# A change to a kernel

A Trainium2 kernel in raw Bass. Each change is traced through the code before it is run; then its result is given, and at the end why.

## The inputs

From the reference program:

~~~python
D_MODEL = 1024
BATCH = 1
SEQ = 512
DEPTH = 1
CHUNK = 64
N_META = 16
D_MIX = D_MODEL
HEAD_DIM = 64
LRU_WIDTH = D_MIX // 4
LRU_HEADS = LRU_WIDTH // HEAD_DIM
CONV_A = 4
LRU_C = 8.0
FOX_WIDTH = D_MIX // 2
FOX_HEADS = FOX_WIDTH // HEAD_DIM
Q_BLOCK = 128
RWKV_WIDTH = D_MIX - LRU_WIDTH - FOX_WIDTH
RWKV_HEADS = RWKV_WIDTH // HEAD_DIM
W_RANK = 64
A_RANK = 64
G_RANK = 128
V_RANK = 32
GN_EPS = 64e-5
A_COLS = 2 * LRU_WIDTH
B_COLS = 3 * FOX_WIDTH + FOX_HEADS
C_COLS = 3 * RWKV_WIDTH + W_RANK + A_RANK + G_RANK
D_IN = A_COLS + B_COLS + C_COLS
C_SPLITS = (RWKV_WIDTH, 2 * RWKV_WIDTH, 3 * RWKV_WIDTH, 3 * RWKV_WIDTH + W_RANK, 3 * RWKV_WIDTH + W_RANK + A_RANK)
D_FF = 2816
CONV_F = 3
EPS = 1e-6
DEPTH_2 = 2
GRID_W = 64
CTX_LEN = 256
A_Q_HEADS = 8
A_KV_HEADS = 2
A_GROUP = A_Q_HEADS // A_KV_HEADS
A_WINDOW = 128
A_BLOCK = 128
B_HEADS = 4
NA_ROWS = 8
NA_COLS = 16
C_CHANNELS = 256
C_CONV_WIDTH = 31
A_Q_W = A_Q_HEADS * HEAD_DIM
A_KV_W = A_KV_HEADS * HEAD_DIM
def setup_inputs(seed=0):
    out = dict(first_inputs(seed))
    for name, value in second_inputs(seed + 1).items():
        if name != "x":
            out[name + "_2"] = value
    return out
def setup_inputs(seed=0):
    import zlib
    import numpy as np
    out = dict(_drawn_inputs(seed))
    spreads = {}
    factors = {'lru_gate_a_b': 29.652,
     'lru_gate_x_b': 8.0,
     'rwkv_w_up': 8.0,
     'rwkv_ln_b': 5.088,
     'ctx_2': 7.267,
     'c_ctx_2': 2.995,
     'b_mod_2': 8.0,
     'a_sink_2': 42.024,
     'nat_bias_2': 64.0,
     'conv_b_2': 8.0,
     'conv_ln_g_2': 22.104,
     'conv_ln_b_2': 53.144}
    for name, (base, spread) in spreads.items():
        noise = np.random.default_rng([zlib.crc32(name.encode()), seed]).standard_normal(out[name].shape)
        drawn = base * np.exp(spread * noise) if base else spread * noise
        out[name] = jnp.asarray(drawn.astype(out[name].dtype))
    for name, factor in factors.items():
        out[name] = (out[name] * factor).astype(out[name].dtype)
    return out
~~~

## The kernel

This version passes the check below. Parts that the changes do not touch are left out, as marked.

~~~python
from contextlib import ExitStack
import numpy as np
import concourse.bass as bass
from concourse import mybir
F32 = mybir.dt.float32
ALU = mybir.AluOpType
ACT = mybir.ActivationFunctionType
AX = mybir.AxisListType
P = 128
D = 1024
KD = D // P
SEQ = 512
# ... lines 13 to 34 left out
NTL = SEQ // P
# ... lines 36 to 39 left out
N_EXP = 16
# ... lines 41 to 133 left out
        self.sem, self.base = sem, 0
    def of(self, n):
        return self.base + n
# ... lines 137 to 140 left out
        self.eng, self.sem, self.n = eng, sem, 0
# ... lines 142 to 159 left out
        self.before, self.turn = [], []
# ... lines 161 to 289 left out
    for src, n, at, which in tiles:
# ... lines 291 to 296 left out
        bank, c, n, at, which = todo[i]
# ... lines 298 to 353 left out
        S = [k.psf[:, 2 * BANK * h:2 * BANK * (h + 1)] for h in range(2)]
# ... lines 355 to 590 left out
def delta_rule(k, hT, OT):
# ... lines 592 to 594 left out
    with ExitStack() as ctx:
        sb = k.alloc(ctx)
        G = sb("G", [P, 2, T1])
# ... lines 598 to 1872 left out
def experts(k, sb, l, mod, ntq, moe, u, uT):
# ... lines 1874 to 1876 left out
    PAIRS = N_EXP // 2
    C = int(ntq > NTL)
    PARTS = 1 + C
    G = C
    LEAD = 1 + G
    N_SC = 2 * NTL + 4 * C
    GB, UB, CG, CU, MISC = 0, 2, 4, 5, 6
    aff = sb("aff", [P, NT2, N_EXP])
    pos = sb("pos", [P, NT2, N_EXP])
    xsL = sb("xsL", [P, KD, 2, CAP_L])
    choL = sb("choL", [P, NTL, 2, CAP_L])
    gatL = sb("gatL", [P, NTL, 2, CAP_L])
    gtL = sb("gtL", [P, 2, NTL, P])
    hidL = sb("hidL", [P, FF])
    htL = sb("htL", [P, KD, P])
    yeL = sb("yeL", [P, D])
    if C:
        xsC = sb("xsC", [P, KD, 2, CAP_C])
        choC = sb("choC", [P, 2, 2, CAP_C])
        gatC = sb("gatC", [P, 2, 2, 2, CAP_C])
        gtC = sb("gtC", [P, 2, 2, P])
        hidC = sb("hidC", [P, BANK])
        htC = sb("htC", [P, KD // 2, P])
        yeC = sb("yeC", [P, BANK])
    if G:
        rows = sb("rows", [P, 2, D])
        index = sb("index", [P, 2], mybir.dt.int32)
    with ExitStack() as ctx:
        route(k, k.alloc(ctx), uT, aff, pos, ntq, moe)
    sg = k.sig
    used, choice, listed, indexed, fetched = (sg[n] for n in ("used", "choice", "listed", "indexed", "fetched"))
    xs_turned, xs_, gatd, gtr, gts = (sg[n] for n in ("xs_turned", "xs", "gatd", "gtr", "gts"))
    silu, hid, htr, hts, yes, scat, added = (sg[n] for n in ("silu", "hid", "htr", "hts", "yes", "scat", "added"))
    chunks = [[stream.take() for _ in range(PAIR_CHUNKS)] for _ in range(PAIRS)]
    with nc.Block() as block:
        @block.tensor
        def _(pe):
            def list_slots(n):
                pe.wait_ge(choice.sem, choice.of(n + 1))
                for t in range(NTL):
                    pe.matmul(ps[:, MISC + 1, 256:257], choL[:, t, :, :].rearrange("p a s -> p (a s)"), c("token")[:, t:t + 1],
                              start=t == 0, stop=t == NTL - 1, skip_group_check=True)
                for t in range(2):
                    mm = pe.matmul(ps[0:HD, MISC + 1, 257:258], choC[:, t, :, :].rearrange("p a s -> p (a s)"),
                                   c("token")[:, NTL + t:NTL + t + 1], start=t == 0, stop=t == 1, skip_group_check=True)
                mm.then_inc(listed.sem, 1)
            def turn_rows(n):
                pe.wait_ge(fetched.sem, fetched.of(32 * (n + 1)))
                for ch in range(KD):
                    mm = pe.transpose(psf[:, UB * BANK + ch * P:UB * BANK + (ch + 1) * P], rows[:, 0, ch * P:(ch + 1) * P],
                                      c("ident"))
                mm.then_inc(xs_turned.sem, 1)
                for ch in range(KD):
                    mm = pe.transpose(ps[:, CU, ch * HD:(ch + 1) * HD], rows[0:HD, 1, ch * P:(ch + 1) * P],
                                      c("ident")[0:HD, 0:HD])
                mm.then_inc(xs_turned.sem, 1)
            def gather(n):
                pe.wait_ge(choice.sem, choice.of(n + 1))
                for ch in range(KD):
                    for t in range(NTL):
                        mm = pe.matmul(psf[:, UB * BANK + ch * P:UB * BANK + (ch + 1) * P], u[:, t, ch * P:(ch + 1) * P],
                                       choL[:, t, :, :].rearrange("p a s -> p (a s)"), start=t == 0, stop=t == NTL - 1,
                                       skip_group_check=True)
                mm.then_inc(xs_turned.sem, 1)
                if C:
                    for ch in range(KD):
                        for t in range(2):
                            mm = pe.matmul(ps[:, CU, ch * HD:(ch + 1) * HD], u[:, NTL + t, ch * P:(ch + 1) * P],
                                           choC[:, t, :, :].rearrange("p a s -> p (a s)"), start=t == 0, stop=t == 1,
                                           skip_group_check=True)
                    mm.then_inc(xs_turned.sem, 1)
            def matrix(n, m, bank, cbank, lhsL, lhsC):
                for kk in range(KD):
                    j = 8 * m + kk
                    stream.wait(pe, chunks[n][j])
                    w = stream.slot(chunks[n][j]).rearrange("p (h a c) -> p h a c", h=2, a=2)
                    for half in range(2):
                        for par in range(2):
                            mm = pe.matmul(ps[HD * par:HD * par + HD, bank + half, :], lhsL(kk, par), w[:, half, par, :],
                                           start=kk == 0, stop=kk == KD - 1, skip_group_check=True)
                    for half in range(2 * C):
                        for par in range(2):
                            q = HD * half + CAP_C * par
                            mm = pe.matmul(ps[q:q + CAP_C, cbank, :], lhsC(kk, par), w[:, half, par, :], start=kk == 0,
                                           stop=kk == KD - 1, skip_group_check=True)
                    mm.then_inc(used.sem, 1)
# ... lines 1963 to 1970 stand in the diff
                    mm = pe.transpose(ps[:, MISC, t * P:(t + 1) * P], gatL[:, t, :, :].rearrange("p a s -> p (a s)"), c("ident"))
                for t in range(2 * C):
                    mm = pe.transpose(ps[:, MISC + 1, t * P:(t + 1) * P], gatC[:, t, :, :, :].rearrange("p h a s -> p (h a s)"),
                                      c("ident"))
                mm.then_inc(gtr.sem, 1)
            def turn_hidden(n):
                for part in range(PARTS):
                    pe.wait_ge(hid.sem, hid.of(PARTS * n + part + 1))
                    for c_ in range(KD if part == 0 else KD // 2):
                        bank = GB + c_ // 4 if part == 0 else CG
                        src = (hidL if part == 0 else hidC)[:, c_ * P:(c_ + 1) * P]
                        mm = pe.transpose(ps[:, bank, (c_ % 4) * P:(c_ % 4 + 1) * P], src, c("ident"))
                    mm.then_inc(htr.sem, 1)
            def scatter(n):
                for i in range(N_SC):
# ... lines 1986 to 1992 stand in the diff
                    else:
                        b = slice(HD * half, HD * half + HD)
                        lhsT, rhs = gtC[b, n % 2, t - NTL, :], yeC[b, :]
                    pe.matmul(ps[:, MISC + half, :], lhsT, rhs, start=True, stop=True,
                              skip_group_check=True).then_inc(scat.sem, 1)
            if G:
                list_slots(0)
                pe.wait_ge(indexed.sem, indexed.of(1))
                list_slots(1)
                turn_rows(0)
            else:
                gather(0)
            for n in range(PAIRS):
                xs = (lambda c_, par: xsL[:, c_, par, :], lambda c_, par: xsC[:, c_, par, :])
# ... lines 2007 to 2012 stand in the diff
                if n + 1 < PAIRS:
                    if G:
                        turn_rows(n + 1)
                    else:
                        gather(n + 1)
# ... lines 2018 to 2025 stand in the diff
                matrix(n, 2, UB, CU, lambda c_, par: htL[:, c_, par * HD:(par + 1) * HD],
                       lambda c_, par: htC[:, c_ % 4, HD * (c_ // 4) + CAP_C * par:HD * (c_ // 4) + CAP_C * par + CAP_C])
            pe.wait_ge(yes.sem, yes.of(PARTS * PAIRS))
            scatter(PAIRS - 1)
        @block.vector
        def _(dve):
            steps = k.steps(dve, "v")
            def is_slot(out, table, n, lo, hi, cap):
                t = table[:, lo:hi, 2 * n:2 * n + 2].unsqueeze(3).to_broadcast([P, hi - lo, 2, cap])
                i = c("iota")[:, 0:cap].unsqueeze(1).unsqueeze(1).to_broadcast([P, hi - lo, 2, cap])
                steps.free(dve.tensor_tensor(out, i, t, ALU.is_equal))
            def times_gate(out, n, lo, hi, cap):
                t = aff[:, lo:hi, 2 * n:2 * n + 2].unsqueeze(3).to_broadcast([P, hi - lo, 2, cap])
                steps.free(dve.tensor_tensor(out, out, t, ALU.mult))
            def choose(n):
                if G:
                    if n >= 1:
                        dve.wait_ge(listed.sem, listed.of(n))
                elif n >= 1:
                    dve.wait_ge(xs_turned.sem, xs_turned.of(PARTS * n))
                is_slot(choL[:, :, :, :], pos, n, 0, NTL, CAP_L)
                if C:
                    is_slot(choC[:, :, :, :], pos, n, NTL, NT2, CAP_C)
                steps.tell(choice.sem)
            def gate(n):
                if n >= 1:
                    dve.wait_ge(gtr.sem, gtr.of(n))
                is_slot(gatL[:, :, :, :], pos, n, 0, NTL, CAP_L)
                for half in range(2 * C):
                    is_slot(gatC[:, :, half, :, :], pos, n, NTL, NT2, CAP_C)
                steps.join()
                times_gate(gatL[:, :, :, :], n, 0, NTL, CAP_L)
                for half in range(2 * C):
                    times_gate(gatC[:, :, half, :, :], n, NTL, NT2, CAP_C)
                steps.tell(gatd.sem)
            def take_index(n):
                dve.wait_ge(listed.sem, listed.of(n + 1))
                if n >= 1:
                    dve.wait_ge(fetched.sem, fetched.of(32 * n))
                steps.free(dve.tensor_copy(index[:, 0:1], ps[:, MISC + 1, 256:257]))
                steps.free(dve.tensor_copy(index[0:HD, 1:2], ps[0:HD, MISC + 1, 257:258]))
                steps.tell(indexed.sem)
            def add(n):
                for i in range(N_SC):
                    dve.wait_ge(scat.sem, scat.of(N_SC * n + i + 1))
                    y = moe[:, i // 2, (i % 2) * BANK:(i % 2 + 1) * BANK]
                    dve.tensor_tensor(y, y, ps[:, MISC + i % 2, :], ALU.add).then_inc(added.sem, 1)
            choose(0)
            if G:
                take_index(0)
                choose(1)
                take_index(1)
            for n in range(PAIRS):
# ... lines 2079 to 2084 stand in the diff
                    h, src = (hidL, psf[:, UB * BANK:(UB + 2) * BANK]) if part == 0 else (hidC, ps[:, CU, :])
# ... lines 2086 to 2093 stand in the diff
        def _(act):
            steps = k.steps(act, "s")
            def modulate(n):
                for part in range(PARTS):
                    act.wait_ge(xs_turned.sem, xs_turned.of(PARTS * n + part + 1))
                    for ch in range(KD):
                        dst, m = (xsL, P) if part == 0 else (xsC, HD)
                        at = (UB if part == 0 else CU) * BANK + ch * m
                        steps.free(act.activation(dst[:, ch, :, :].rearrange("p a s -> p (a s)"), psf[:, at:at + m], ACT.Identity,
                                                  scale=mod[:, 4 * KD + ch, part:part + 1], bias=mod[:, 3 * KD + ch, part:part + 1]))
                    steps.tell(xs_.sem)
            modulate(0)
            for n in range(PAIRS):
                act.wait_ge(used.sem, used.of(PAIR_CHUNKS * n + 8))
                act.activation(hidL[:, :], psf[:, GB * BANK:(GB + 2) * BANK], ACT.Silu).then_inc(silu.sem, 1)
                if C:
                    act.activation(hidC[:, :], ps[:, CG, :], ACT.Silu).then_inc(silu.sem, 1)
                act.wait_ge(gtr.sem, gtr.of(n + 1))
                steps.free(act.copy(gtL[:, n % 2, :, :], ps[:, MISC, :].rearrange("p (t q) -> p t q", t=NTL)))
                if C:
                    steps.free(act.copy(gtC[:, n % 2, :, :], ps[:, MISC + 1, 0:2 * P].rearrange("p (t q) -> p t q", t=2)))
                steps.tell(gts.sem)
                act.wait_ge(htr.sem, htr.of(PARTS * n + 1))
                act.copy(htL[:, :, :], psf[:, GB * BANK:(GB + 2) * BANK].rearrange("p (k s) -> p k s", k=KD)).then_inc(hts.sem, 1)
                if C:
                    act.wait_ge(htr.sem, htr.of(PARTS * n + 2))
                    act.copy(htC[:, :, :], ps[:, CG, :].rearrange("p (k s) -> p k s", k=4)).then_inc(hts.sem, 1)
                if n + 1 < PAIRS:
                    modulate(n + 1)
                act.wait_ge(used.sem, used.of(PAIR_CHUNKS * n + 24))
                act.copy(yeL[:, :], psf[:, UB * BANK:(UB + 2) * BANK]).then_inc(yes.sem, 1)
                if C:
                    act.copy(yeC[:, :], ps[:, CU, :]).then_inc(yes.sem, 1)
            act.wait_ge(yes.sem, yes.of(PARTS * PAIRS))
        if G:
            @block.gpsimd
            def _(pool):
                pool.wait_ge(sg["kept"].sem, sg["kept"].of(0))
                for n in range(PAIRS):
                    pool.wait_ge(indexed.sem, indexed.of(n + 1))
                    if n >= 1:
                        pool.wait_ge(xs_turned.sem, xs_turned.of(PARTS * n))
                    pool.indirect_dma_start(rows[:, 0, :], None, k.rows[:, :],
                                            bass.IndirectOffsetOnAxis(index[:, 0:1], 0)).then_inc(fetched.sem, 16)
                    pool.indirect_dma_start(rows[0:HD, 1, :], None, k.rows[:, :],
                                            bass.IndirectOffsetOnAxis(index[0:HD, 1:2], 0)).then_inc(fetched.sem, 16)
        @block.sync
        def _(sp):
            stream.issue(sp)
    used.close(PAIR_CHUNKS * PAIRS)
    for s in (choice, gatd, gtr, gts):
        s.close(PAIRS)
    for s in (xs_turned, xs_, silu, hid, htr, hts, yes):
        s.close(PARTS * PAIRS)
    if G:
        listed.close(PAIRS)
        indexed.close(PAIRS)
        fetched.close(32 * PAIRS)
    scat.close(N_SC * PAIRS)
    added.close(N_SC * PAIRS)
def route(k, sb, uT, aff, pos, ntq, moe):
    nc, c, c2 = k.nc, k.c, k.c2
    made, moved, low = k.sig["made"], k.sig["moved"], k.sig["low"]
    ps = k.ps
    nx = sb("nx", [P, NT2])
    affT = sb("affT", [N_EXP, T2])
    work = sb("work", [N_EXP, T2])
    best = sb("best", [N_EXP, 8])
    one = sb("one_", [N_EXP, T2])
    parts = [(0, SEQ, CAP_L)] + ([(SEQ, CTX, CAP_C)] if ntq > NTL else [])
    r = c2("router", 0, KD * N_EXP).rearrange("p (k e) -> p k e", k=KD)
    with nc.Block() as block:
        @block.tensor
        def _(pe):
            for t in range(ntq):
                for c_ in range(KD):
                    mm = pe.matmul(ps[:, 0, t * N_EXP:(t + 1) * N_EXP], uT[:, c_, P * t:P * t + P], r[:, c_, :],
                                   start=c_ == 0, stop=c_ == KD - 1, skip_group_check=True)
            mm.then_inc(made.sem, 1)
            pe.wait_ge(moved.sem, moved.of(1))
# ... lines 2174 to 2226 left out
SIGNALS = ["product", "taken_v", "taken_s", "load", "squared", "rooted", "meant", "meant2", "rooted2", "normed", "scores", "row_max", "exp", "probs",
           "turned", "pt", "out", "out_taken", "low", "fine", "fin2", "made", "moved", "flipped", "stored",
           "multiplied", "used", "choice", "xs", "gatd", "gtr", "gts", "silu", "hid", "htr", "hts", "yes", "scat",
           "added", "kept", "listed", "indexed", "fetched", "xs_turned", "rotated", "rot_taken", "filtered", "z_turned", "z_meant", "z_rooted", "z_normed",
# ... lines 2231 to 2357 left out
    sent.update(w2=np.concatenate(w2), w_mod=np.concatenate([column_chunks(w) for w in a["w_mod_2"]]), cols2=np.stack(cols2), rows2=np.stack(rows2), bias=bias,
                ctx=a["ctx_2"][0].reshape(2, P, D).transpose(1, 0, 2),
                w_exp=expert_chunks(a["w_gate_2"], a["w_up_2"], a["w_down_2"]))
# ... lines 2361 to 2374 left out
~~~

## The check

Each version is built for the chip and then run in the instruction-level simulator with its race detector on. The run must end, and the outputs must be finite and agree with the reference within bounds. A version can fail by a data race, a semaphore race, a deadlock, NaN or inf, wrong values, a read of memory that it has not written, or a refusal by the build. The simulator fills memory that was never written with NaN and refuses most reads of bytes that still belong to an earlier tile.

## Change 1, to the kernel above

~~~diff
--- before.py
+++ after.py
@@ -1963,8 +1963,8 @@
                     stream.freed(chunks[n][j], used.sem, used.of(PAIR_CHUNKS * n + j + 1))
             def turn_gates(n):
                 pe.wait_ge(gatd.sem, gatd.of(n + 1))
-                if n >= 2:
-                    pe.wait_ge(added.sem, added.of(N_SC * (n - 1)))
+                if n >= 1:
+                    pe.wait_ge(added.sem, added.of(N_SC * n))
                 if G:
                     pe.wait_ge(indexed.sem, indexed.of(min(n + LEAD, PAIRS)))
                 for t in range(NTL):
@@ -1986,7 +1986,7 @@
                     if n >= 1 or i >= 2:
                         pe.wait_ge(added.sem, added.of(N_SC * n + i - 1))
                     if i == 1 and G:
-                        pe.wait_ge(indexed.sem, indexed.of(min(n + LEAD + 2, PAIRS)))
+                        pe.wait_ge(indexed.sem, indexed.of(min(n + LEAD + 1, PAIRS)))
                     t, half = i // 2, i % 2
                     if t < NTL:
                         lhsT, rhs = gtL[:, n % 2, t, :], yeL[:, half * BANK:(half + 1) * BANK]
@@ -2007,6 +2007,9 @@
                 pe.wait_ge(xs_.sem, xs_.of(PARTS * (n + 1)))
                 matrix(n, 0, GB, CG, *xs)
                 pe.wait_ge(yes.sem, yes.of(PARTS * n))
+                if n >= 1:
+                    pe.wait_ge(gts.sem, gts.of(n))
+                    scatter(n - 1)
                 matrix(n, 1, UB, CU, *xs)
                 turn_gates(n)
                 turn_hidden(n)
@@ -2018,8 +2021,6 @@
                 pe.wait_ge(gts.sem, gts.of(n + 1))
                 if G and n + LEAD < PAIRS:
                     list_slots(n + LEAD)
-                if n >= 1:
-                    scatter(n - 1)
                 pe.wait_ge(hts.sem, hts.of(PARTS * (n + 1)))
                 if n + 1 < PAIRS:
                     pe.wait_ge(xs_.sem, xs_.of(PARTS * (n + 2)))
@@ -2079,6 +2080,8 @@
                 if n + LEAD < PAIRS:
                     choose(n + LEAD)
                 gate(n)
+                if n >= 1:
+                    add(n - 1)
                 for part in range(PARTS):
                     dve.wait_ge(used.sem, used.of(PAIR_CHUNKS * n + 16))
                     dve.wait_ge(silu.sem, silu.of(PARTS * n + part + 1))
@@ -2086,8 +2089,6 @@
                     dve.tensor_tensor(h[:, :], h[:, :], src, ALU.mult).then_inc(hid.sem, 1)
                 if G and n + LEAD < PAIRS:
                     take_index(n + LEAD)
-                if n >= 1:
-                    add(n - 1)
             add(PAIRS - 1)
             dve.wait_ge(added.sem, added.of(N_SC * PAIRS))
         @block.scalar
~~~

### Trace

1. The hunks in order.
 - `turn_gates`: from n=1, waits for `added.of(N_SC * n)`; it used to wait for n-1 from n=2. Banks 6 and 7.
 - `scatter`: at i=1 the `indexed` threshold falls from n+LEAD+2 to n+LEAD+1.
 - PE loop: a `gts.of(n)` wait and `scatter(n - 1)` go between matrix 0 and matrix 1.
 - PE loop: the old `scatter(n - 1)` after `list_slots` goes.
 - DVE loop: `add(n - 1)` moves to after `gate(n)`.
 - DVE loop: the old `add(n - 1)` after `take_index` goes.

2. Constants. PAIRS=8. With C=1: LEAD=2, PARTS=2, N_SC=12. With C=0: LEAD=1, PARTS=1, N_SC=8. MISC is bank 6, MISC+1 bank 7. Bank 7 holds the context gate turns (columns 0-255), the slot lists (256, 257) and odd scatters.

3. Can `turn_gates(n)` deadlock on `added` 12n? At n=1 it needs 12. PE has already issued scatter(0). DVE trip 1 runs choose(3), gate(1), add(0), and none of these needs turn_gates(1): choose(3) waits `listed` 3, from list_slots(2) in PE trip 0; gate(1) waits `gtr` 1, from turn_gates(0). At n=4: choose(6) needs `listed` 6, from list_slots(5) in PE trip 3; gate(4) needs `gtr` 4; add(3) yields `added` 48. At n=7 no choose runs and `added` reaches 84. Had add stayed after the `hid` products and take_index, turn_gates would have waited on products that DVE can make but on a list PE had not made; the moved `add(n - 1)` closes that cycle.

4. Can scatter(n-1) itself stall? It follows `pe.wait_ge(yes.sem, yes.of(PARTS * n))`, met by ACT at the end of trip n-1 after `used` 24n. `gts.of(n)` comes from ACT trip n-1 too. Inside, i=2 of scatter(0) waits `added` 1, met by add(0) i=0 after `scat` 1. For scatter(3), i=0 waits 35, already reached since turn_gates(3) waited 36; i=11 waits 46, from add(3) i=9. The ping-pong advances.

5. The `indexed` threshold. In PE trip n, scatter(n-1) i=1 waits min(n+2, 8). Trip 1: 3, from take_index(2) in DVE trip 0. Trip 4: 6, from take_index(5) in DVE trip 3. Trips 6 and 7: 8, from take_index(7) in DVE trip 5. The old threshold would have been n+3, whose take_index(n+2) stands behind `hid` and add, a deadlock; the new number avoids it.

6. Does n+2 protect the list in bank 7? The newest list before scatter(n-1) is list_slots(n+1), from PE trip n-1, and take_index(n+1) reads it and gives `indexed` n+2. The first bank-7 write of scatter is i=1, after that wait. list_slots(n+2) now follows the whole scatter, so it is not overwritten before its reader.

7. Bank collisions, which the Trainium skill's PSUM page says arise between any two engines in one bank and quadrant, reads included. ACT reads banks 6 and 7 for pair n-1 before `gts` n; scatter waits for that. DVE add(n-1) reads them until `added` 12n, and turn_gates(n) waits for exactly that, so ACT's copies for pair n come later still. list_slots(n+2) comes after `gts.of(n + 1)`, and take_index after `listed`. Even i=0 of scatter(n-1), in bank 6, meets no list reader, since take_index reads bank 7 only. Clean.

8. Operands of scatter(n-1): `gtL[:, (n-1) % 2]` is complete at `gts` n, and ACT writes the other half only after turn_gates(n). `yeL`/`yeC` are complete at `yes` 2n; ACT rewrites them after `used` 24n+24, from matrix 2 of trip n, later on PE than scatter. PE matmuls complete in program order, so the overwrite is ordered. The `moe` tile of add(n) i follows add(n-1) i through `added`, PE and `scat`.

9. Does matrix 1 still have clean UB and CU? The `yes` wait remains in front of it, and scatter touches neither bank. turn_rows(n+1) still follows turn_hidden's `hid` waits. `hidL` is unaffected. DVE's `steps` helper body is left out, but add does not use it: it waits for `scat` and raises `added`, after gate(n), which ends in `tell`.

10. C=0: no lists. scatter(n-1) needs `yes` n and `gts` n; choose(n+1) needs `xs_turned` n+1 from gather(n) in the previous trip. turn_gates(n) waits 8n. No cycle.

11. The tail: PE waits `yes` 16, then scatter(7): `gts` 8 was waited in trip 7, i=0 waits 83, i=1 waits min(10, 8)=8. DVE's final add(7) brings `added` to 96, matching `close(N_SC * PAIRS)`.

12. Weighing: no fault found. The riskiest new access is scatter(n-1) i=1 writing bank 7 ahead of the next list; `indexed.of(min(n + LEAD + 1, PAIRS))` closes it, and the moved add keeps the handshake free of a cycle. The forecast is a pass.

Verdict before the run: it passes the check (chance of passing: 94 in 100).

### Result

The version passed the check. It also gave the right result on a Trainium2 chip.

## Why change 1 passed

A near version failed with a data race:

~~~text
RaceCondition: Single-core race (core 0)
READ(yeL_125) without proper synchronization with prior op WRITE(yeL_125) which is Activation instruction #561, but this READ is only synchronized with Activation instructions through #560.
Prior Instruction I-13021 : ACT TensorCopy wait:S[used]>=24 out=[dt.float32@yeL_125_set:[[1024, 128], [1, 1024]]] in=[dt.float32@ps_set+1024:[[4096, 128], [1, 1024]]]  update:S[yes]++1
[cut]
~~~

From that version to this one:

~~~diff
--- before.py
+++ after.py
@@ -1964,6 +1964,6 @@
             def turn_gates(n):
                 pe.wait_ge(gatd.sem, gatd.of(n + 1))
-                if n >= 2:
-                    pe.wait_ge(added.sem, added.of(N_SC * (n - 1)))
+                if n >= 1:
+                    pe.wait_ge(added.sem, added.of(N_SC * n))
                 if G:
                     pe.wait_ge(indexed.sem, indexed.of(min(n + LEAD, PAIRS)))
@@ -1987,5 +1987,5 @@
                         pe.wait_ge(added.sem, added.of(N_SC * n + i - 1))
                     if i == 1 and G:
-                        pe.wait_ge(indexed.sem, indexed.of(min(n + LEAD + 2, PAIRS)))
+                        pe.wait_ge(indexed.sem, indexed.of(min(n + LEAD + 1, PAIRS)))
                     t, half = i // 2, i % 2
                     if t < NTL:
@@ -2007,8 +2007,8 @@
                 pe.wait_ge(xs_.sem, xs_.of(PARTS * (n + 1)))
                 matrix(n, 0, GB, CG, *xs)
+                pe.wait_ge(yes.sem, yes.of(PARTS * n))
                 if n >= 1:
                     pe.wait_ge(gts.sem, gts.of(n))
                     scatter(n - 1)
-                pe.wait_ge(yes.sem, yes.of(PARTS * n))
                 matrix(n, 1, UB, CU, *xs)
                 turn_gates(n)
@@ -2081,4 +2081,6 @@
                     choose(n + LEAD)
                 gate(n)
+                if n >= 1:
+                    add(n - 1)
                 for part in range(PARTS):
                     dve.wait_ge(used.sem, used.of(PAIR_CHUNKS * n + 16))
@@ -2088,6 +2090,4 @@
                 if G and n + LEAD < PAIRS:
                     take_index(n + LEAD)
-                if n >= 1:
-                    add(n - 1)
             add(PAIRS - 1)
             dve.wait_ge(added.sem, added.of(N_SC * PAIRS))
~~~

The easy break is the earlier read of `yeL`. In trip 1 the printed order is `pe.wait_ge(yes.sem, yes.of(PARTS * n))`, `pe.wait_ge(gts.sem, gts.of(n))`, `scatter(n - 1)`. With two parts, the first wait asks for `yes` 2, so both of ACT's copies for pair 0 are done. Of the operands of scatter(0), `gts` 1 covers only `gtL` and `gtC`, which ACT copies earlier in the trip.

The near version issued `scatter(n - 1)` before the `yes` wait. Its message names the write: an ACT copy waiting for `used` 24, writing `yeL` and raising `yes`, which is pair 0's copy. The reader is not named; it is likely the matmul at i=0 of scatter(0), which has no `added` wait. The rule, from the message and the code, is that a wait must cover the write of each operand that another engine makes in the same Block before the read.

The near version also kept `add(n - 1)` behind the `hid` products and `indexed` at LEAD+2. In trip 1, scatter(0) would need `indexed` 4 and `added` 1, while DVE waits for `used` 40 from the later matrix 1: a deadlock by the code, not run. Here `add` comes before the products and the threshold is 3, set by `take_index(2)`. `turn_gates` waits for `added` 12n before it rewrites banks 6 and 7.

The trace in hindsight. The forecast was right. Steps 4 and 8 decide it: they put scatter behind `yes` 2n, the wait the near version placed too late.

Step 3 is false in "products that DVE can make": with a late add, the trip 1 product waits for `used` 24+16=40 from matrix 1, issued after scatter(0). PE would stop inside scatter, by i=2 at `added` 1, before `turn_gates`.

Step 9 rested on the left-out `steps` helper; the pass shows no fault from it here. The result also settles the handshake of step 5 and the bank order of step 7 for the run made. Step 12 ranked the `indexed` threshold first, while the near version's run failed on `yeL`.

To carry over. When a consumer block moves earlier on its queue, list every operand it reads and check that a wait for each operand's producer still stands in front of it; then check that the partner engine can serve its inner waits before anything issued later on that queue.
